# A change to a kernel

A Trainium2 kernel in raw Bass. Each change is traced through the code before it is run; then its result is given, and at the end why.

## The inputs

From the reference program:

~~~python
D_MODEL = 1024
BATCH = 1
SEQ = 256
DEPTH = 2
PLE_DIM = 256
SC_WIDTH = 512
SC_CONV = 3
GLA_HEADS = 4
GLA_DK = 64
GLA_DV = 128
GLA_GATE_RANK = 16
GLA_TAU = 16.0
GLA_CHUNK = 64
MLA_HEADS = 4
MLA_NOPE = 128
MLA_ROPE = 64
MLA_V = 128
MLA_Q_RANK = 256
MLA_KV_RANK = 128
ROPE_THETA = 10000.0
Q_BLOCK = 128
N_GROUPS = 8
EXPERTS_PER_GROUP = 8
N_EXPERTS = N_GROUPS * EXPERTS_PER_GROUP
TOP_K = 2
EXPERT_HIDDEN = 256
MOE_BLOCK = 128
DN_ALPHA = (2 * DEPTH) ** 0.25
DN_BETA = (8 * DEPTH) ** -0.25
LN_EPS = 1e-5
RMS_EPS = 1e-6
GLA_QK = GLA_HEADS * GLA_DK
GLA_VW = GLA_HEADS * GLA_DV
MLA_QK = MLA_NOPE + MLA_ROPE
MLA_VW = MLA_HEADS * MLA_V
IN_SPLIT_SIZES = (SC_WIDTH, SC_WIDTH, SC_WIDTH,
                  GLA_QK, GLA_QK, GLA_VW, GLA_GATE_RANK, GLA_VW,
                  MLA_Q_RANK, MLA_KV_RANK, MLA_ROPE,
                  D_MODEL, D_MODEL, D_MODEL)
BR_WIDTH = SC_WIDTH + GLA_VW + MLA_VW
kernel_name = "hybrid_conv_gla_mla_hmoe_deepnorm"
~~~

The reference program's inputs, by name, type and shape:

~~~text
x: float32 [1, 256, 1024]
p: float32 [2, 1, 256, 256]
positions: int32 [1, 256]
ln0_g: float32 [1024]
ln0_b: float32 [1024]
w_in: float32 [2, 1024, 6608]
w_conv: float32 [2, 3, 512]
w_gla_gate: float32 [2, 16, 256]
b_gla_gate: float32 [2, 256]
gla_norm_g: float32 [2, 128]
mla_q_norm_g: float32 [2, 256]
mla_kv_norm_g: float32 [2, 128]
w_uq: float32 [2, 256, 768]
w_ukv: float32 [2, 128, 1024]
w_br: float32 [2, 1536, 1024]
w_o: float32 [2, 1024, 1024]
ln1_g: float32 [2, 1024]
ln1_b: float32 [2, 1024]
w_grp: float32 [2, 1024, 8]
b_grp: float32 [2, 8]
w_exp: float32 [2, 1024, 8, 8]
b_exp: float32 [2, 8, 8]
w_gate: float32 [2, 64, 1024, 256]
w_up: float32 [2, 64, 1024, 256]
w_down: float32 [2, 64, 256, 1024]
ln2_g: float32 [2, 1024]
ln2_b: float32 [2, 1024]
w_ple_gate: float32 [2, 1024, 1024]
b_ple_gate: float32 [2, 1024]
w_ple_up: float32 [2, 256, 1024]
ln3_g: float32 [2, 1024]
ln3_b: float32 [2, 1024]
~~~

## The kernel

This version passes the check below. Parts that the changes do not touch are left out, as marked.

~~~python
from contextlib import ExitStack
import numpy as np
import concourse.bass as bass
from concourse import mybir
F32 = mybir.dt.float32
I32 = mybir.dt.int32
U32 = mybir.dt.uint32
ALU = mybir.AluOpType
ACT = mybir.ActivationFunctionType
AX = mybir.AxisListType
D, SEQ, DEPTH, PLE = 1024, 256, 2, 256
T, K = SEQ // 128, D // 128
SC, GH, DK, DV, LR, CH = 512, 4, 64, 128, 16, 64
TAU = 16.0
MH, NOPE, ROPE, MV, QR, KVR = 4, 128, 64, 128, 256, 128
# ... lines 16 to 26 left out
LAT = QR + KVR + ROPE
C_GATE = C_LAT + LAT
RING = 12
SLOT = 2048
GROUPS = NE // 4
# ... lines 32 to 40 stand in the diff
    JOBS += [f"gate_{_b}P", f"gate_{_b}Q", f"br_{_b}0", f"br_{_b}1"]
    if _b == "a":
        JOBS += ["ybT"]
JOBS += ["mT0_lo", "mT0_hi", "mT1_lo", "mT1_hi", "wo00", "wo01", "wo10", "wo11", "x1T0_lo", "x1T0_hi", "none", "none", "logit0", "x1T1_lo", "x1T1_hi", "none",
         "none", "rank", "none", "none", "none", "none", "acc0", "acc1"]
# ... lines 46 to 66 left out
    for L in range(DEPTH):
# ... lines 68 to 94 left out
def build(nc, a):
    ctx = ExitStack()
    with ctx:
        def sb(name, shape, dt=F32):
            return ctx.enter_context(nc.sbuf_tensor(name, shape, dt))
        def sem(name):
            return ctx.enter_context(nc.semaphore(name))
        ring = sb("ring", [128, RING, SLOT])
        x = sb("x", [128, T, D])
        xT = sb("xT", [128, K, SEQ])
        ident = sb("ident", [128, 128])
# ... lines 106 to 124 left out
        vecT = sb("vecT", [128, 65])
# ... lines 126 to 132 left out
        S = sb("scratch", [128, NS])
        used = [0]
        def area(n):
            o = used[0]
            used[0] += n
            assert used[0] <= NS, used[0]
            return o
        def v2(o, *dims):
            n = int(np.prod(dims))
            ap = S[:, o:o + n]
            if len(dims) == 1:
                return ap
            if len(dims) == 2:
                return ap.rearrange("p (a b) -> p a b", a=dims[0])
            if len(dims) == 3:
                return ap.rearrange("p (a b c) -> p a b c", a=dims[0], b=dims[1])
        oM = area(4096)
# ... lines 150 to 163 left out
        vg = v2(area(1024), T, 512)
        rs = v2(area(1024), T, GH, DV)
# ... lines 166 to 168 left out
        lat = v2(oL, T, LAT)
        cqT = v2(oL + 896, 2, SEQ)
        ckvT = v2(oL + 896 + 512, SEQ)
        pT0 = v2(oL, MH, SEQ)
        pT1 = v2(oL + 1024, MH, 128)
        vm = v2(area(1024), T, 512)
        oKr = area(512)
        krT = v2(oKr, 2, SEQ)
        qrT = v2(area(512), 2, SEQ)
        oS = area(1536)
        sc0 = v2(oS, MH, 128)
# ... lines 180 to 186 stand in the diff
        slot0 = NS - 9 * SLOT
        assert used[0] == slot0 + 8 * SLOT
        oQ = area(1024)
        qnT = v2(oQ, MH, SEQ)
        ycT = v2(oQ, MH, SEQ)
# ... lines 192 to 197 left out
        ln0rows = S[0:16, oK:oK + 128]
        yT = {"a": yaT, "b": ybT, "c": ycT}
        junk = v2(oE, 8, 128)
# ... lines 201 to 206 stand in the diff
        x1T = [xT[:, :, 0:128], pads[:, 0:1024].rearrange("p (k n) -> p k n", k=K)]
        gmask_f = qk[:, 0, 0:128]
        used[0] = 0
        Pw = [v2(area(256), T, 128) for _ in range(2)]
# ... lines 211 to 238 left out
        full = [sem(f"job_full{p}") for p in range(4)]
        free = [sem(f"job_free{p}") for p in range(4)]
        landed = [sem(f"landed{i}") for i in range(SLOTS)]
        over_landed = [sem(f"over_landed{i}") for i in range(SLOTS)]
        ring_free = sem("ring_free")
        x_ready = sem("x_ready")
        small = sem("small_loads")
        pre = [sem("first_x0"), sem("first_x1")]
        pre_pos, pre_vec = sem("first_positions"), sem("first_vec")
        x_begun = sem("x_begun")
        ln0_full, lnT_ready, xfinal = sem("ln0_full"), sem("lnT_ready"), sem("x_final")
        wgg_zero = sem("wgg_zero")
        inv_ready, pads_zero = sem("inv_ready"), sem("pads_zero")
        consts, ident_ready = sem("consts"), sem("ident_ready")
        dve_chain, act_chain = sem("dve_chain"), sem("act_chain")
        pool_chain = sem("pool_chain")
        ev = {n: sem(n) for n in (
            "lat_squares lat_normed kr_ready zabs_ready lnz_ready "
            "bcum_ready exps_ready gla_in_ready ktF_ready qr_ready "
# ... lines 258 to 265 stand in the diff
        sig_used, pgs_sig = sem("sig_used"), sem("ple_sigmoid")
        P_ready, gathered, xg_a, xg_d = sem("P_ready"), sem("gathered"), sem("xg_by_act"), sem("xg_by_dve")
        pwt_full, pwt_ready = sem("pwt_full"), sem("pwt_ready")
        h_full, silu_ready, h_ready = sem("h_full"), sem("silu_ready"), sem("h_ready")
        ht_full, ht_ready = sem("ht_full"), sem("ht_ready")
        y_full, y_ready, y_high = sem("y_full"), sem("y_ready"), sem("y_high")
        combined = sem("combined")
        out_done = sem("out_done")
        passed = sem("waits_passed")
        power_in, power_out = sem("power_in"), sem("power_out")
        eps_added, mixed = sem("eps_added"), sem("mixed")
        first_rank, second_logits, first_P = sem("first_rank"), sem("second_logits"), sem("first_P")
        gathered_low = sem("gathered_low")
        weights_ready = sem("weights_ready")
        def bank(p, i=0):
            return 2 * (p % 4) + i
        def job(name):
            n = JOBS.index(name)
            return n % 4, len([j for j in JOBS[n % 4:n:4] if j != "none"])
        def pair(name):
            p = job(name)[0]
            return ps[:, 2 * p:2 * p + 2, :].rearrange("p a b -> p (a b)")
        def half(name, i):
            return ps[:, 2 * job(name)[0] + i, :]
        def wait_full(eng, name, L):
            p, i = job(name)
            eng.wait_ge(full[p], L * JOBS_OF[p] + (i + 1))
        def wait_free(eng, name, L):
            p, i = job(name)
            eng.wait_ge(free[p], L * JOBS_OF[p] + (i + 1))
        def wait_read(eng, name, L):
            p, i = job(name)
            eng.wait_ge(free[p], L * JOBS_OF[p] + (i + 2))
# ... lines 299 to 307 left out
        def unit(name, L):
            return slot_ap(PLAN[L]["slots"][unit_pos(name)])
        def wait_unit(eng, name, L):
            q = unit_pos(name)
            eng.wait_ge(landed[PLAN[L]["slots"][q]], 16 * PLAN[L]["land"][q])
# ... lines 313 to 317 left out
        def once(eng, name, L):
            eng.wait_ge(ev[name], L + 1)
# ... lines 320 to 324 left out
            def link(self, ins):
                self.c += 1
                ins.then_inc(self.s, 1)
                self.eng.wait_ge(self.s, self.base + self.c)
        def xT_turn(L, rnd, t):
            return 6 * L + 2 * rnd + t + 1
        def power(L, what, t=0):
# ... lines 332 to 335 left out
        def _(sp):
# ... lines 337 to 382 left out
            for L in range(DEPTH):
                for q, name in enumerate(UNITS):
# ... lines 385 to 397 left out
                    elif name.startswith("gate_"):
                        c0 = C_GATE + D * BROW[name[5]] + 512 * int(name[6])
# ... lines 400 to 485 left out
        def _(pool):
# ... lines 487 to 494 left out
            pool.memset(ident[:, :], 0.0).then_inc(pool_chain, 1)
# ... lines 496 to 541 left out
        def _(pe):
            mm = pe.matmul
            def start_job(name, L):
# ... lines 545 to 551 stand in the diff
                per = nk // len(units)
                w = [unit(un, L).rearrange("p (k n) -> p k n", k=per) for un in units]
                out = pair(name)
                for m in range(4):
                    for k in range(nk):
                        ins = mm(out[:, m * SEQ:m * SEQ + SEQ], w[k // per][:, k % per, m * 128:m * 128 + 128],
                                 rhs[:, k, :], start=(k == 0), stop=(k == nk - 1))
# ... lines 559 to 565 stand in the diff
                        wait_unit(pe, un, L)
                    start_job(name, L)
                w = [unit(un, L)[:, 0:4 * ncols].rearrange("p (k n) -> p k n", k=4) for un in units]
                for k in range(K):
                    ins = mm(half(name, t)[:, 0:ncols], xT[:, k, 128 * t:128 * t + 128], w[k // 4][:, k % 4, :],
                             start=(k == 0), stop=(k == K - 1))
                    if k == 0:
                        flush(ins)
                if t == T - 1:
                    end_job(name, ins)
                    pe_release(len(units))
            def tm(name, units, L, ncols):
                for t in range(T):
                    tm_tile(name, units, L, ncols, t)
            pending = [0]
            def pe_release(n):
                pending[0] += n
            def flush(ins):
# ... lines 584 to 589 stand in the diff
            def transposes_of_x(prefix, rnd, L, t):
                for n, part in enumerate(("lo", "hi")):
                    name = f"{prefix}{t}_{part}"
# ... lines 593 to 602 left out
            def wait_xT(prefix, L, t):
                for part in ("lo", "hi"):
                    wait_read(pe, f"{prefix}{t}_{part}", L)
# ... lines 606 to 621 left out
            pe.transpose(ps[:, 6, 0:16], ln0rows, ident[0:16, 0:16]).then_inc(ln0_full, 1)
# ... lines 623 to 625 left out
            keep_clock(ps[:, 7, :].rearrange("p (a n) -> p a n", a=4), IDLE["first xT"])
            for L in range(DEPTH):
                wait_xT("xT", L, 0)
# ... lines 629 to 641 stand in the diff
                start_job("glr", L)
                wl = wlr.rearrange("p k n -> p (k n)")
                for k in range(K):
                    j, n = k % 4, (LR if k == K - 1 else 32)
                    ins = mm(pair("glr")[32 * j:32 * j + n, 0:SEQ], wl[:, LR * k:LR * k + n], xT[:, k, :],
# ... lines 647 to 650 left out
                wait_read(pe, "glr", L)
# ... lines 652 to 664 left out
                once(pe, "kr_ready", L)
                start_job("krT", L)
                for i in range(2):
                    for t in range(T):
# ... lines 669 to 675 stand in the diff
                wuq = unit("uq", L)[:, 0:2 * MH * (NOPE + ROPE)].rearrange("p (k h n) -> p k h n", k=2, h=MH)
                first = True
                for h in range(MH):
# ... lines 679 to 732 left out
                def scores(name, t, nkeys):
                    start_job(name, L)
                    for h in range(MH):
# ... lines 736 to 738 left out
                        ins = mm(pair(name)[:, o:o + nkeys], qrT[:, h // 2, 128 * t:128 * t + 128],
                                 krT[:, h % 2, 0:nkeys], start=False, stop=True)
                    end_job(name, ins)
                for n in ("qn", "kn", "qrT", "krT"):
# ... lines 743 to 749 stand in the diff
                        p0, t = 64 * (c % 2), c // 2
                        for i in range(2):
                            ins = mm(half(name, c % 2)[:, i * 256:i * 256 + 256], kt[p0:p0 + 64, t, i, :],
                                     vg[p0:p0 + 64, t, i * 256:i * 256 + 256], start=True, stop=True)
                    end_job(name, ins)
# ... lines 755 to 762 stand in the diff
                for h in range(MH):
                    ins = pe.transpose(pair("pT0")[:, h * SEQ:h * SEQ + 128], sc0[:, h, :], ident[:, :])
                    if h == 0:
                        flush(ins)
# ... lines 767 to 772 left out
                wait_read(pe, "AT", L)
                wait_read(pe, "kv2", L)
                start_job("glao", L)
                for t in range(T):
                    for h in range(GH):
                        o = half("glao", t)[:, h * 128:h * 128 + 128]
                        ins = mm(o, ATm[:, t, h, :], vg[:, t, h * 128:h * 128 + 128], start=True, stop=True,
                                 skip_group_check=True)
                        for cc in range(2):
                            c = 2 * t + cc
                            if c:
                                ins = mm(o[64 * cc:64 * cc + 64, :], qpad[:, h, 64 * c:64 * c + 64],
# ... lines 785 to 790 stand in the diff
                start_job("yc", L)
                for h in range(MH):
                    o = h * SEQ
                    ins = mm(pair("yc")[:, o:o + SEQ], vm[:, 0, h * 128:h * 128 + 128], pT0[:, h, :],
# ... lines 795 to 800 left out
                def yb_transposes():
                    wait_read(pe, "glao", L)
                    start_job("ybT", L)
                    for h in range(GH):
                        for t in range(T):
                            o = h * SEQ + t * 128
                            ins = pe.transpose(pair("ybT")[:, o:o + 128], rs[:, t, h, :], ident[:, :])
# ... lines 808 to 852 stand in the diff
                    w = unit(f"wbr_{b}{h}", L).rearrange("p (k n) -> p k n", k=4)
                    if h == 0:
# ... lines 855 to 874 left out
                for n, b in enumerate(BRANCHES):
# ... lines 876 to 878 left out
                    else:
                        wait_read(pe, {"b": "ybT", "c": "yc"}[b], L)
# ... lines 881 to 919 left out
                def rank_of_first_tile():
# ... lines 921 to 924 left out
                    mm(r[:, NE:3 * NE], ones[:, :], asg[:, 0, :].unsqueeze(1).to_broadcast([128, 2, NE]),
                       start=False, stop=False, skip_group_check=True).then_inc(first_rank, 1)
# ... lines 927 to 971 left out
                end_job("rank", mm(r[:, 2 * NE:3 * NE], ones[:, :], asg[:, 1, :], start=False, stop=True,
                                   skip_group_check=True))
                pe_release(1)
                begin_acc(1).then_inc(ev["acc_begun"], 1)
# ... lines 976 to 1061 left out
                def section(s0, ends):
                    c0 = L * ALLG + s0
# ... lines 1064 to 1090 left out
                    if ends:
                        pe.wait_ge(pwt_ready, c0 + MID)
# ... lines 1093 to 1143 left out
        def _(act):
            ch = Chain(act, act_chain)
            link = ch.link
            def done(name, ins):
                ins.then_inc(free[job(name)[0]], 1)
            def copy_out(name, L, dst, src):
                wait_full(act, name, L)
                done(name, act.copy(dst, src))
# ... lines 1152 to 1169 left out
            act.wait_ge(ev["ang_ready"], 1)
            act.activation(sin[:, :, :], sin[:, :, :], ACT.Sin)
            act.activation(cos[:, :, :], cos[:, :, :], ACT.Sin).then_inc(ev["cs_ready"], 1)
# ... lines 1173 to 1178 stand in the diff
                                   accum_out=st[:, 2 * t:2 * t + 1])
# ... lines 1180 to 1188 stand in the diff
                ins = act.copy(qk[:, 2:4, :].rearrange("p a n -> p (a n)"), half("gqk", 1))
                done("gqk", ins)
                once(act, "lat_squares", L)
                copy_out("glr", L, glrT, pair("glr")[:, 0:SEQ])
                once(act, "zabs_ready", L)
                link(act.activation(za, za, ACT.Exp, scale=-1.0))
                act.activation(za, za, ACT.Ln, bias=1.0).then_inc(ev["lnz_ready"], 1)
                wait_read(act, "vecT", L)
                wait_full(act, "latT", L)
# ... lines 1198 to 1204 left out
                act.activation(E2, bcum, ACT.Exp, scale=-1.0 / TAU)
                for i in range(2):
                    for c in range(4):
# ... lines 1208 to 1214 stand in the diff
                copy_out("qrT", L, qrT.rearrange("p a n -> p (a n)"), pair("qrT")[:, 0:512])
                for t, sct in ((0, sc0), (1, sc1)):
                    once(act, f"max{t}_ready", L)
                    for h in range(MH):
                        ins = act.activation(sct[:, h, :], sct[:, h, :], ACT.Exp, scale=SCALE,
# ... lines 1220 to 1228 stand in the diff
                        i = 40 + 4 * t + h
                        ins = act.activation(junk_o[:, 4 * t + h, :], half("glao", t)[:, h * 128:h * 128 + 128], ACT.Square,
                                             scale=DV ** -0.5, accum_out=st[:, i:i + 1])
                ins.then_inc(ev["o_squares"], 1)
                copy_out("yc", L, ycT.rearrange("p a n -> p (a n)"), pair("yc"))
                for n, b in enumerate(BRANCHES):
                    wait_full(act, f"gate_{b}P", L)
# ... lines 1236 to 1245 left out
                act.mul(alpha_ident, ident[:, :], ALPHA).then_inc(ev["alpha_ready"], 1)
# ... lines 1247 to 1259 left out
                permuted(0, 0, K).then_inc(ev["xp0_ready"], 1)
# ... lines 1261 to 1266 left out
                ins.then_inc(ev["gexp_ready"], 1)
                once(act, "dtop_ready", L)
                act.activation(rt[:, :, 19:20], rt[:, :, 18:19], ACT.Exp).then_inc(ev["etop_ready"], 1)
                act.wait_ge(second_logits, L + 1)
                permuted(1, 0, 4).then_inc(ev["xp_ready"], 1)
                permuted(1, 4, K).then_inc(ev["xp_high_ready"], 1)
                def take_gather(c):
                    act.wait_ge(gathered_low, c)
                    act.copy(xgT[:, 0:4, :].rearrange("p k n -> p (k n)"), ps[:, 0, :]).then_inc(xg_a, 1)
                def take_silu(c):
                    act.wait_ge(h_full, c)
                    act.activation(silu, ps[:, 2, 0:256], ACT.Silu).then_inc(silu_ready, 1)
                def take_hidden(c):
                    act.wait_ge(ht_full, c)
                    act.copy(hT.rearrange("p c n -> p (c n)"), ps[:, 3, 0:256]).then_inc(ht_ready, 1)
                def take_down(c):
                    act.wait_ge(y_full, c)
                    act.copy(ysb[:, 0:512], ps[:, 0, :]).then_inc(y_ready, 1)
                def section(s0):
                    c0 = L * ALLG + s0
# ... lines 1287 to 1323 left out
        def _(dve):
            ch = Chain(dve, dve_chain)
            link = ch.link
            def done(name, ins):
                ins.then_inc(free[job(name)[0]], 1)
            def signal(name, ins):
                ins.then_inc(ev[name], 1)
            def alone_inc(s_):
                dve.sem_inc(s_, 1)
# ... lines 1333 to 1336 left out
            def normalise_x(src, L, what, t):
                dve.wait_ge(power_out, power(L, what, t))
                dve.tensor_scalar(x[:, t, :], src[:, t, :], mv[:, t, 0:1], rstd[:, t:t + 1],
                                  ALU.subtract, ALU.mult).then_inc(x_ready, 1)
# ... lines 1341 to 1378 left out
            c1 = 6.28125
# ... lines 1380 to 1388 left out
            signal("ang_ready", ins)
            for L in range(DEPTH):
                xT_high("xT", L, 1, lnT)
                wait_ln3(dve, L)
# ... lines 1393 to 1398 stand in the diff
                done("lat", ins)
                wait_read(dve, "lat", L)
                dve.wait_ge(ev["cs_ready"], 1)
# ... lines 1402 to 1413 left out
                signal("kr_ready", ins)
                dve.wait_ge(power_out, power(L, "lat"))
                for t in range(T):
                    dve.tensor_scalar(lat[:, t, 0:QR], lat[:, t, 0:QR], st[:, 4 + 2 * t:5 + 2 * t], None, ALU.mult)
# ... lines 1418 to 1423 stand in the diff
                wait_full(dve, "z", L)
                for i in range(2):
                    ins = dve.tensor_scalar(zb[:, i, :], pair("z")[:, i * SEQ:i * SEQ + SEQ], vecT[:, 12 + i:13 + i],
                                            None, ALU.add)
                done("z", ins)
                wait_read(dve, "z", L)
# ... lines 1430 to 1435 stand in the diff
                    for c in range(4):
                        o = slice(64 * c, 64 * c + 64)
                        ins = dve.tensor_tensor_scan(bcum[:, i, o], ones[:, 0:64], zb[:, i, o], 0.0, ALU.mult, ALU.add)
                link(ins)
# ... lines 1440 to 1445 stand in the diff
                signal("router_sums_ready", dve.tensor_reduce(router_sums[:, NLG:2 * NLG], wr.rearrange("p k n -> p n k"),
                                                              AX.X, ALU.add))
                once(dve, "exps_ready", L)
                wait_read(dve, "gqk", L)
                ins = dve.tensor_tensor(ktF, qk[:, 2:4, :], E3, ALU.mult)
                signal("ktF_ready", ins)
                dve.tensor_tensor(ke, qk[:, 2:4, :], E2, ALU.mult)
                for h in range(GH):
# ... lines 1454 to 1459 stand in the diff
                    q1, q2 = qv[:, t, :, 0:32], qv[:, t, :, 32:64]
                    cb = cos[:, t, :].unsqueeze(1).to_broadcast([128, MH, 32])
# ... lines 1462 to 1467 left out
                wait_read(dve, "qr", L)
# ... lines 1469 to 1471 left out
                wait_full(dve, "vv", L)
                ins = dve.tensor_copy(vm.rearrange("p a n -> p (a n)"), pair("vv"))
                done("vv", ins)
                wait_full(dve, "ktT", L)
                dve.tensor_copy(kt.rearrange("p t i n -> p (t i n)"), pair("ktT")[:, 0:512])
                sums = half("ktT", 1)
                dve.tensor_tensor(br, br, sums[:, 0:NLG], ALU.add)
# ... lines 1479 to 1484 stand in the diff
                                          gmask[:, :].unsqueeze(1).to_broadcast([128, T * GH, 128]),
                                          pair("AT").rearrange("p (a n) -> p a n", n=128))
                done("AT", ins)
# ... lines 1488 to 1505 left out
                wait_read(dve, "qrT", L)
                mask_and_max(0, "sc0", sc0, 128)
                kvp = [half("kv0", 0), half("kv0", 1), half("kv2", 0)]
                wait_full(dve, "kv0", L)
                link(dve.tensor_copy(St[:, 0, :, :].rearrange("p i n -> p (i n)"), kvp[0]))
                for c in (1, 2):
                    if c == 2:
                        wait_full(dve, "kv2", L)
# ... lines 1514 to 1517 left out
                    if c == 1:
                        done("kv0", ins)
                        wait_read(dve, "kv0", L)
                    else:
# ... lines 1522 to 1531 stand in the diff
                    else:
                        dve.tensor_tensor(xs[2], x11, x21, ALU.subtract)
                        ins = dve.tensor_tensor(xs[3], x12, xs[1], ALU.subtract)
                    ins.then_inc(xs_ready, 1)
                    dve.wait_ge(xs_ready, 2 * L + (1 if first else 2))
                def weight_sum(n, b, i):
                    g = 3 * L + n
                    w11, w12, w21, w22 = (unit(f"gate_{b}{j}", L) for j in ("00", "10", "01", "11"))
                    t2 = ws[b]
                    if i == 0:
                        wait_unit(dve, f"gate_{b}10", L)
                        wait_unit(dve, f"gate_{b}11", L)
                        ins = dve.tensor_tensor(w12, w22, w12, ALU.subtract)
                    elif i == 1:
                        wait_unit(dve, f"gate_{b}00", L)
                        ins = dve.tensor_tensor(t2, w12, w11, ALU.add)
                    elif i == 2:
                        ins = dve.tensor_tensor(w11, w22, t2, ALU.subtract)
                    else:
                        wait_unit(dve, f"gate_{b}01", L)
# ... lines 1552 to 1566 stand in the diff
                for tap in (1, 0):
                    for i in range(4):
                        ins = dve.scalar_tensor_tensor(ac[:, i, :], u[:, i, tap:SEQ + tap],
                                                       vecT[:, 4 * tap + i:4 * tap + i + 1], ac[:, i, :],
                                                       ALU.mult, ALU.add)
                    link(ins)
                wait_read(dve, "ab", L)
# ... lines 1574 to 1580 stand in the diff
                wait_full(dve, "glao", L)
                for t in range(T):
                    for h in range(GH):
                        ins = dve.scalar_tensor_tensor(rs[:, t, h, :], half("glao", t)[:, h * 128:h * 128 + 128],
# ... lines 1585 to 1592 left out
                def wait_product(n, i):
                    dve.wait_ge(product_full, 5 * (3 * L + n) + i)
                for n, b in enumerate(BRANCHES):
# ... lines 1596 to 1603 left out
                    wait_full(dve, f"gate_{b}P", L)
# ... lines 1605 to 1615 left out
                    wait_full(dve, f"gate_{b}Q", L)
                    ins = dve.tensor_tensor(u2, u2, pd, ALU.add)
                    done(f"gate_{b}Q", ins)
                    wait_read(dve, f"gate_{b}Q", L)
# ... lines 1620 to 1648 left out
                def centre_and_gain(t):
                    wait_unit(dve, "ln1", L)
                    for part in ("lo", "hi"):
                        wait_full(dve, f"x1T{t}_{part}", L)
                    dve.wait_ge(power_in, 6 * L + t + 3)
                    dve.scalar_tensor_tensor(x[:, t, :], x[:, t, :], mv[:, t, 0:1], rows_of("ln1", L)[:, 0, :],
                                             ALU.subtract, ALU.mult).then_inc(x_ready, 1)
# ... lines 1656 to 1798 left out
                def section(s0, m0):
                    c0 = L * ALLG + s0
# ... lines 1801 to 1845 left out
                with dve.Else():
# ... lines 1847 to 1850 left out
                    dve.sem_inc(ev["table_ready"], 1)
# ... lines 1852 to 1860 left out
                for t in range(T):
# ... lines 1862 to 1866 left out
                    dve.sem_inc(free[job(f"acc{t}")[0]], 1)
# ... lines 1868 to 1923 left out
~~~

## The check

Each version is built for the chip and then run in the instruction-level simulator with its race detector on. The run must end, and the outputs must be finite and agree with the reference within bounds. A version can fail by a data race, a semaphore race, a deadlock, NaN or inf, wrong values, a read of memory that it has not written, or a refusal by the build. The simulator fills memory that was never written with NaN and refuses most reads of bytes that still belong to an earlier tile.

## Change 1, to the kernel above

~~~diff
--- before.py
+++ after.py
@@ -32,9 +32,9 @@
 OVER = 16
 ALLG = GROUPS + OVER // 4
 ROUND = 2
-JOBS = ["xT0_lo", "xT0_hi", "xT1_lo", "xT1_hi", "lat", "gr", "gqk", "vecT", "glr", "z", "latT", "krT", "gv", "qn",
-        "qr", "kn", "vv", "ktT", "ab", "qrT", "AT", "sc0", "kv0", "kv2", "sc1", "ac", "ax", "pT0", "pT1", "glao",
-        "yc"]
+JOBS = ["xT0_lo", "xT0_hi", "xT1_lo", "xT1_hi", "lat", "grP", "gqk", "vecT", "glr", "z", "latT", "krT", "gvQ",
+        "gvR", "qn", "qr", "kn", "vv", "ktT", "ab", "qrT", "AT", "sc0", "kv0", "kv2", "sc1", "cxP", "cxQ", "pT0", "pT1",
+        "glao", "uT", "yc", "none", "none"]
 BRANCHES = ("a", "c", "b")
 BROW = {"a": 0, "b": 1, "c": 2}
 for _b in BRANCHES:
@@ -180,7 +180,8 @@
         sc1 = v2(oS + 512, MH, SEQ)
         qr = v2(oS, T, MH, ROPE)
         rope_tmp = [v2(oS + 512 + 256 * i, T, MH, ROPE // 2) for i in range(4)]
-        yaT = v2(area(1024), 4, SEQ)
+        oYa = area(1024)
+        yaT = v2(oYa, 4, SEQ)
         oAc = area(1024)
         ac = v2(oAc, 4, SEQ)
         u = v2(area(4 * (SEQ + 2)), 4, SEQ + 2)
@@ -201,6 +202,11 @@
         junk_o = v2(oSt, 8, 128)
         xs = [v2(oE + 512 * i, 4, 128) for i in range(2)] + [v2(oKt + 512 * i, 4, 128) for i in range(2)]
         ws = {b: v2(oM if b == "a" else oKr, SLOT) for b in BRANCHES}
+        xs_rv = [v2(oQ + 512 * i, 4, 128) for i in range(4)]
+        xs_cx = [v2(o, 4, 128) for o in (oM + 2048, oM + 2560, oM + 3072, oAc)]
+        t1_rv, t1_cx = v2(oYa, SLOT), v2(oM, SLOT)
+        cx_u = v2(oM + 3584, 512)
+        cx = v2(oAc, T, 512)
         glrT = za[:, 0, :]
         router_sums = v2(oAc, 2 * NLG)
         wr_bias = v2(oAc + 2 * NLG, K, NLG)
@@ -258,8 +264,12 @@
             "ya_ready max0_ready exp0_ready "
             "soft0_ready max1_ready exp1_ready soft1_ready o_squares "
             "xp0_ready xp_ready xp_high_ready gmax_ready gexp_ready dtop_ready etop_ready asg0_ready asg_ready over_ready table_ready "
-            "alpha_ready acc_begun router_sums_ready cs_ready ang_ready").split()}
+            "alpha_ready acc_begun router_sums_ready "
+            "xs_rv_ready ws_rv_ready first_rv first_r rs_ready vg_ready silu_ready_rs "
+            "xs_cx_ready ws_cx_ready t2_cx_ready t4_cx_ready u_ready cs_ready ang_ready").split()}
         ws_ready, xs_ready = sem("weight_sums"), sem("x_sums")
+        rv_full, rv_read = sem("rv_products"), sem("rv_products_read")
+        cx_full, cx_read = sem("cx_products"), sem("cx_products_read")
         product_full, product_read = sem("product_full"), sem("product_read")
         sig_ready = sem("sig_ready")
         gate_summed, merged_ready = sem("gate_summed"), sem("merged_ready")
@@ -545,7 +555,7 @@
                 wait_free(pe, name, L)
             def end_job(name, ins):
                 ins.then_inc(full[job(name)[0]], 1)
-            def fm(name, units, L, nk=K, rhs=None, m_of=None):
+            def fm(name, units, L, nk=K, rhs=None, release=True):
                 for un in units:
                     wait_unit(pe, un, L)
                 start_job(name, L)
@@ -559,7 +569,8 @@
                         if m == 0 and k == 0:
                             flush(ins)
                 end_job(name, ins)
-                pe_release(len(units))
+                if release:
+                    pe_release(len(units))
             def tm_tile(name, units, L, ncols, t):
                 if t == 0:
                     for un in units:
@@ -584,6 +595,19 @@
                 if pending[0]:
                     ins.then_inc(ring_free, pending[0])
                     pending[0] = 0
+            def product(out, lhsT, rhs, more=False, signal=None):
+                for k in range(4):
+                    ins = mm(out, lhsT[:, k, :], rhs[:, k, :], start=(k == 0 and not more), stop=(k == 3),
+                             skip_group_check=True)
+                    if k == 0:
+                        flush(ins)
+                if signal is not None:
+                    ins.then_inc(signal, 1)
+                return ins
+            def quarters(name, L):
+                return [unit(f"{name}{i}", L).rearrange("p (k n) -> p k n", k=4) for i in range(2)]
+            def blocks(ap):
+                return ap.rearrange("p (k n) -> p k n", k=4)
             def keep_clock(out, n):
                 for _ in range(n):
                     mm(out, ident[:, :], ident[:, :].unsqueeze(1).to_broadcast([128, out.shape[1], 128]), start=True, stop=True)
@@ -629,13 +653,19 @@
                 tm_tile("lat", ("lat0", "lat1"), L, LAT, 0)
                 pe_release(2 if L else 0)
                 transposes_of_x("xT", 0, L, 1)
-                tm_tile("gr", ("gr0", "gr1"), L, 512, 0)
+                x11, x12, x22 = xT[:, 0:4, 0:128], xT[:, 4:8, 0:128], xT[:, 4:8, 128:256]
+                r0, r1 = quarters("gr", L)
+                v0, v1 = quarters("gv", L)
+                wait_unit(pe, "gr0", L)
+                start_job("grP", L)
+                product(half("grP", 0), x11, r0)
+                wait_unit(pe, "gr1", L)
+                end_job("grP", product(half("grP", 1), x12, r1))
                 wait_xT("xT", L, 1)
                 tm_tile("lat", ("lat0", "lat1"), L, LAT, 1)
                 pe.wait_ge(xfinal, xT_turn(L, 0, 1))
                 pe_release(1)
-                tm_tile("gr", ("gr0", "gr1"), L, 512, 1)
-                fm("gqk", ("gqk0", "gqk1"), L, rhs=xT)
+                fm("gqk", ("gqk0", "gqk1"), L, rhs=xT, release=False)
                 pe.wait_ge(small, L * (16 * SMALL_LOADS) + 16 * SMALL_LOADS)
                 start_job("vecT", L)
                 end_job("vecT", pe.transpose(pair("vecT")[:, 0:65], vec[:, :], ident[0:65, 0:65]))
@@ -669,7 +699,19 @@
                         o = i * SEQ + t * 128
                         ins = pe.transpose(pair("krT")[:, o:o + 128], krp[:, t, i, :], ident[:, :])
                 end_job("krT", ins)
-                tm("gv", ("gv0", "gv1"), L, 512)
+                once(pe, "xs_rv_ready", L)
+                once(pe, "ws_rv_ready", L)
+                start_job("gvQ", L)
+                product(half("gvQ", 0), xs_rv[0], blocks(t1_rv), False, rv_full)
+                product(half("gvQ", 1), xs_rv[2], v0, False, rv_full)
+                start_job("gvR", L)
+                end_job("gvR", product(half("gvR", 0), xs_rv[1], r0))
+                pe_release(1)
+                pe.wait_ge(rv_read, 2 * L + 1)
+                product(half("gvQ", 0), xs_rv[3], v1, True, rv_full)
+                pe.wait_ge(rv_read, 2 * L + 2)
+                end_job("gvQ", product(half("gvQ", 1), x22, r1, True))
+                pe_release(5)
                 wait_read(pe, "latT", L)
                 wait_unit(pe, "uq", L)
                 start_job("qn", L)
@@ -743,7 +785,7 @@
                     wait_read(pe, n, L)
                 scores("sc0", 0, 128)
                 wait_read(pe, "ktT", L)
-                wait_read(pe, "gv", L)
+                once(pe, "vg_ready", L)
                 def increments(name, chunks):
                     start_job(name, L)
                     for c in chunks:
@@ -755,8 +797,28 @@
                 increments("kv0", (0, 1))
                 increments("kv2", (2,))
                 scores("sc1", 1, SEQ)
-                fm("ac", ("ac0", "ac1"), L, rhs=xT)
-                fm("ax", ("ax0", "ax1"), L, rhs=xT)
+                c0, c1 = quarters("ac", L)
+                x0, x1 = quarters("ax", L)
+                wait_unit(pe, "ac0", L)
+                start_job("cxP", L)
+                product(half("cxP", 0), x11, c0, False, cx_full)
+                once(pe, "xs_cx_ready", L)
+                once(pe, "ws_cx_ready", L)
+                start_job("cxQ", L)
+                product(half("cxQ", 0), xs_cx[0], blocks(t1_cx), False, cx_full)
+                product(half("cxQ", 1), xs_cx[2], x0, False, cx_full)
+                wait_unit(pe, "ac1", L)
+                pe.wait_ge(cx_read, 3 * L + 1)
+                product(half("cxP", 0), x12, c1, True, cx_full)
+                once(pe, "t2_cx_ready", L)
+                end_job("cxP", product(half("cxP", 1), xs_cx[1], c0))
+                pe.wait_ge(cx_read, 3 * L + 2)
+                product(half("cxQ", 0), xs_cx[3], x1, True, cx_full)
+                once(pe, "t4_cx_ready", L)
+                pe_release(1)
+                pe.wait_ge(cx_read, 3 * L + 3)
+                end_job("cxQ", product(half("cxQ", 1), x22, c1, True))
+                pe_release(3)
                 once(pe, "soft0_ready", L)
                 once(pe, "soft1_ready", L)
                 start_job("pT0", L)
@@ -785,6 +847,13 @@
                                          St[:, c - 1, h // 2, (h % 2) * 128:(h % 2) * 128 + 128],
                                          start=False, stop=True, skip_group_check=True)
                 end_job("glao", ins)
+                once(pe, "u_ready", L)
+                start_job("uT", L)
+                for i in range(4):
+                    for t in range(T):
+                        o = i * SEQ + t * 128
+                        ins = pe.transpose(pair("uT")[:, o:o + 128], cx[:, t, 128 * i:128 * i + 128], ident[:, :])
+                end_job("uT", ins)
                 wait_read(pe, "pT0", L)
                 wait_read(pe, "pT1", L)
                 wait_read(pe, "vv", L)
@@ -808,45 +877,34 @@
                             if h == 0 and t == 0:
                                 flush(ins)
                     end_job("ybT", ins)
-                def product(out, lhsT, rhs, more=False, signal=True):
-                    for k in range(4):
-                        ins = mm(out, lhsT[:, k, :], rhs[:, k, :], start=(k == 0 and not more), stop=(k == 3),
-                                 skip_group_check=True)
-                        if k == 0:
-                            flush(ins)
-                    if signal:
-                        ins.then_inc(product_full, 1)
-                    return ins
                 def gate(n, b):
                     g = 3 * L + n
-                    x11, x12 = xT[:, 0:4, 0:128], xT[:, 4:8, 0:128]
-                    x22 = xT[:, 4:8, 128:256]
                     w11, t3, w21, w22 = (unit(f"gate_{b}{i}", L).rearrange("p (k n) -> p k n", k=4)
                                          for i in ("00", "10", "01", "11"))
                     t1, t2, t4 = w11, ws[b].rearrange("p (k n) -> p k n", k=4), w21
                     wait_unit(pe, f"gate_{b}00", L)
                     start_job(f"gate_{b}P", L)
-                    product(half(f"gate_{b}P", 0), x11, w11)
+                    product(half(f"gate_{b}P", 0), x11, w11, False, product_full)
                     pe.wait_ge(xs_ready, 2 * L + 1)
                     pe.wait_ge(ws_ready, 4 * g + 2)
-                    product(half(f"gate_{b}P", 1), xs[1], t2)
+                    product(half(f"gate_{b}P", 1), xs[1], t2, False, product_full)
                     wait_unit(pe, f"gate_{b}01", L)
                     pe.wait_ge(product_read, 3 * g + 1)
-                    end_job(f"gate_{b}P", product(half(f"gate_{b}P", 0), x12, w21, True, False))
+                    end_job(f"gate_{b}P", product(half(f"gate_{b}P", 0), x12, w21, True))
                     start_job(f"gate_{b}Q", L)
                     pe.wait_ge(ws_ready, 4 * g + 3)
-                    product(half(f"gate_{b}Q", 0), xs[0], t1)
+                    product(half(f"gate_{b}Q", 0), xs[0], t1, False, product_full)
                     pe_release(1)
                     pe.wait_ge(xs_ready, 2 * L + 2)
-                    product(half(f"gate_{b}Q", 1), xs[2], t3)
+                    product(half(f"gate_{b}Q", 1), xs[2], t3, False, product_full)
                     pe_release(1)
                     wait_unit(pe, f"gate_{b}11", L)
                     pe.wait_ge(product_read, 3 * g + 2)
-                    product(half(f"gate_{b}Q", 0), xs[3], w22, True)
+                    product(half(f"gate_{b}Q", 0), xs[3], w22, True, product_full)
                     pe_release(1)
                     pe.wait_ge(ws_ready, 4 * g + 4)
                     pe.wait_ge(product_read, 3 * g + 3)
-                    end_job(f"gate_{b}Q", product(half(f"gate_{b}Q", 1), x22, t4, True, False))
+                    end_job(f"gate_{b}Q", product(half(f"gate_{b}Q", 1), x22, t4, True))
                     pe_release(1)
                 def branch(b, t, h):
                     wait_unit(pe, f"wbr_{b}{h}", L)
@@ -1173,6 +1231,8 @@
             for L in range(DEPTH):
                 if L:
                     xT_low("xT", L, 1, lnT)
+                wait_full(act, "grP", L)
+                act.copy(rs[:, 1, :, :].rearrange("p h n -> p (h n)"), half("grP", 0)).then_inc(ev["first_rv"], 1)
                 wait_read(act, "lat", L)
                 for t in range(T):
                     act.activation(junk[:, 3 * t:3 * t + 2, :].rearrange("p a n -> p (a n)"), lat[:, t, 0:QR], ACT.Square, scale=QR ** -0.5,
@@ -1180,9 +1240,6 @@
                     ins = act.activation(junk[:, 3 * t + 2, :], lat[:, t, QR:QR + KVR], ACT.Square, scale=KVR ** -0.5,
                                          accum_out=st[:, 2 * t + 1:2 * t + 2])
                 ins.then_inc(ev["lat_squares"], 1)
-                wait_full(act, "gr", L)
-                ins = act.activation(rs.rearrange("p t h n -> p (t h n)"), pair("gr"), ACT.Silu)
-                done("gr", ins)
                 wait_full(act, "gqk", L)
                 act.wait_ge(consts, 1)
                 act.mul(qk[:, 0:2, :].rearrange("p a n -> p (a n)"), half("gqk", 0), DK ** -0.5)
@@ -1208,7 +1265,6 @@
                         ins = act.activation(E3[:, i, 64 * c:64 * c + 64], bcum[:, i, 64 * c:64 * c + 64], ACT.Exp,
                                              scale=-1.0 / TAU, bias=st[:, 8 + 4 * i + c:9 + 4 * i + c])
                 ins.then_inc(ev["exps_ready"], 1)
-                copy_out("gv", L, vg.rearrange("p a n -> p (a n)"), pair("gv"))
                 copy_out("qn", L, qnT.rearrange("p a n -> p (a n)"), pair("qn"))
                 copy_out("kn", L, knT.rearrange("p a n -> p (a n)"), pair("kn"))
                 copy_out("ab", L, yaT.rearrange("p a n -> p (a n)"), pair("ab"))
@@ -1220,9 +1276,13 @@
                                              bias=st[:, 24 + 4 * t + h:25 + 4 * t + h],
                                              accum_out=st[:, 32 + 4 * t + h:33 + 4 * t + h])
                     ins.then_inc(ev[f"exp{t}_ready"], 1)
-                copy_out("ac", L, ac.rearrange("p a n -> p (a n)"), pair("ac"))
+                once(act, "rs_ready", L)
+                once(act, "first_r", L)
+                flat = rs.rearrange("p t h n -> p (t h n)")
+                act.activation(flat, flat, ACT.Silu).then_inc(ev["silu_ready_rs"], 1)
                 copy_out("pT0", L, pT0.rearrange("p a n -> p (a n)"), pair("pT0"))
                 copy_out("pT1", L, pT1.rearrange("p a n -> p (a n)"), pair("pT1")[:, 0:512])
+                copy_out("uT", L, u[:, :, 2:SEQ + 2], pair("uT").rearrange("p (a n) -> p a n", a=4))
                 wait_full(act, "glao", L)
                 for t in range(T):
                     for h in range(GH):
@@ -1393,6 +1453,23 @@
                 for t in range(T):
                     gain_and_bias(rows_ln3(L), L, 0, t)
                 link(dve.memset(u[:, :, 0:2], 0.0))
+                x11, x12 = xT[:, 0:4, 0:128], xT[:, 4:8, 0:128]
+                x21, x22 = xT[:, 0:4, 128:256], xT[:, 4:8, 128:256]
+                def all_x_sums(out, name):
+                    link(dve.tensor_tensor(out[0], x21, x22, ALU.add))
+                    link(dve.tensor_tensor(out[1], out[0], x11, ALU.subtract))
+                    link(dve.tensor_tensor(out[2], x11, x21, ALU.subtract))
+                    signal(name, dve.tensor_tensor(out[3], x12, out[1], ALU.subtract))
+                for part in ("xT0_lo", "xT1_lo", "xT0_hi", "xT1_hi"):
+                    wait_read(dve, part, L)
+                all_x_sums(xs_rv, "xs_rv_ready")
+                rs_t = [rs[:, t, :, :].rearrange("p h n -> p (h n)") for t in range(T)]
+                once(dve, "first_rv", L)
+                wait_full(dve, "grP", L)
+                ins = dve.tensor_tensor(rs_t[0], rs_t[1], half("grP", 1), ALU.add)
+                ins.then_inc(ev["first_r"], 1)
+                once(dve, "first_r", L)
+                alone_inc(free[job("grP")[0]])
                 wait_full(dve, "lat", L)
                 for t in range(T):
                     ins = dve.tensor_copy(lat[:, t, :], half("lat", t)[:, 0:LAT])
@@ -1418,6 +1495,20 @@
                     ins = dve.tensor_scalar(lat[:, t, QR:QR + KVR], lat[:, t, QR:QR + KVR],
                                             st[:, 5 + 2 * t:6 + 2 * t], None, ALU.mult)
                 signal("lat_normed", ins)
+                r0, r1, v0, v1 = (unit(n_, L) for n_ in ("gr0", "gr1", "gv0", "gv1"))
+                wait_unit(dve, "gr0", L)
+                wait_unit(dve, "gv0", L)
+                link(dve.tensor_tensor(t1_rv, v0, r0, ALU.subtract))
+                wait_unit(dve, "gv1", L)
+                link(dve.tensor_tensor(v0, v1, v0, ALU.subtract))
+                link(dve.tensor_tensor(r0, v1, t1_rv, ALU.subtract))
+                wait_unit(dve, "gr1", L)
+                signal("ws_rv_ready", dve.tensor_tensor(r1, r1, r0, ALU.subtract))
+                def rv_wait(i):
+                    dve.wait_ge(rv_full, 3 * L + i)
+                def rv_taken(i, ins):
+                    ins.then_inc(rv_read, 1)
+                    dve.wait_ge(rv_read, 2 * L + i)
                 wait_full(dve, "vecT", L)
                 done("vecT", dve.tensor_copy(vecT[:, :], pair("vecT")[:, 0:65]))
                 wait_read(dve, "vecT", L)
@@ -1430,6 +1521,8 @@
                 link(dve.tensor_scalar(za, zb, -1.0, None, ALU.mult))
                 ins = dve.tensor_tensor(za, za, zb, ALU.max)
                 signal("zabs_ready", ins)
+                rv_wait(1)
+                rv_taken(1, dve.tensor_tensor(vg[:, 1, :], rs_t[1], half("gvQ", 0), ALU.add))
                 once(dve, "lnz_ready", L)
                 link(dve.scalar_tensor_tensor(zb, zb, 0.0, za, ALU.min, ALU.subtract))
                 for i in range(2):
@@ -1440,6 +1533,8 @@
                 last = bcum.rearrange("p i (c n) -> p i c n", c=4)[:, :, :, 63]
                 ins = dve.tensor_scalar(st[:, 8:16].rearrange("p (i c) -> p i c", i=2), last, 1.0 / TAU, None, ALU.mult)
                 signal("bcum_ready", ins)
+                rv_wait(2)
+                rv_taken(2, dve.tensor_tensor(vg[:, 1, :], vg[:, 1, :], half("gvQ", 1), ALU.add))
                 link(dve.tensor_tensor(wr_bias, wr, vecT[:, 25:33].unsqueeze(2).to_broadcast([128, K, NLG]), ALU.mult))
                 dve.tensor_reduce(router_sums[:, 0:NLG], wr_bias.rearrange("p k n -> p n k"), AX.X, ALU.add)
                 link(dve.tensor_tensor(wr, wr, vecT[:, 17:25].unsqueeze(2).to_broadcast([128, K, NLG]), ALU.mult))
@@ -1454,6 +1549,17 @@
                     o = slice(64 * (h % 2), 64 * (h % 2) + 64)
                     ins = dve.tensor_tensor(qpad[o, h, :], qk[o, h // 2, :], E1[o, h // 2, :], ALU.mult)
                 signal("gla_in_ready", ins)
+                wait_full(dve, "gvR", L)
+                dve.tensor_tensor(vg[:, 1, :], vg[:, 1, :], half("gvR", 0), ALU.add)
+                link(dve.tensor_tensor(rs_t[1], rs_t[1], half("gvR", 0), ALU.add))
+                alone_inc(free[job("gvR")[0]])
+                rv_wait(3)
+                signal("vg_ready", dve.tensor_tensor(vg[:, 0, :], rs_t[1], half("gvQ", 0), ALU.add))
+                wait_full(dve, "gvQ", L)
+                signal("rs_ready", dve.tensor_tensor(rs_t[1], rs_t[1], half("gvQ", 1), ALU.add))
+                once(dve, "vg_ready", L)
+                once(dve, "rs_ready", L)
+                alone_inc(free[job("gvQ")[0]])
                 wait_full(dve, "qr", L)
                 qv = ps[:, bank(job("qr")[0]):bank(job("qr")[0]) + 2, 0:MH * ROPE].rearrange("p t (h n) -> p t h n", h=MH)
                 for t in range(T):
@@ -1479,6 +1585,19 @@
                 ins = dve.scalar_tensor_tensor(wr, sums[:, NLG:2 * NLG].unsqueeze(1).to_broadcast([128, K, NLG]),
                                                -1.0 / D, wr, ALU.mult, ALU.add)
                 done("ktT", ins)
+                wait_read(dve, "ktT", L)
+                c0, c1, x0, x1 = (unit(n_, L) for n_ in ("ac0", "ac1", "ax0", "ax1"))
+                all_x_sums(xs_cx, "xs_cx_ready")
+                wait_unit(dve, "ac0", L)
+                wait_unit(dve, "ax0", L)
+                link(dve.tensor_tensor(t1_cx, x0, c0, ALU.subtract))
+                wait_unit(dve, "ax1", L)
+                signal("ws_cx_ready", dve.tensor_tensor(x0, x1, x0, ALU.subtract))
+                def cx_wait(i):
+                    dve.wait_ge(cx_full, 5 * L + i)
+                def cx_taken(i, ins):
+                    ins.then_inc(cx_read, 1)
+                    dve.wait_ge(cx_read, 3 * L + i)
                 wait_full(dve, "AT", L)
                 alone(dve)
                 ins = dve.copy_predicated(ATm.rearrange("p t h n -> p (t h) n"),
@@ -1522,10 +1641,16 @@
                         done("kv2", ins)
                 normalise(0, sc0, 128)
                 mask_and_max(1, "sc1", sc1, SEQ)
+                cx_wait(1)
+                cx_taken(1, dve.tensor_copy(cx_u, half("cxP", 0)))
                 normalise(1, sc1, SEQ)
+                cx_wait(2)
+                cx_taken(2, dve.tensor_tensor(cx[:, 1, :], cx_u, half("cxQ", 0), ALU.add))
+                signal("t2_cx_ready", dve.tensor_tensor(c0, x1, t1_cx, ALU.subtract))
+                once(dve, "t2_cx_ready", L)
+                cx_wait(3)
+                cx_taken(3, dve.tensor_tensor(cx[:, 1, :], cx[:, 1, :], half("cxQ", 1), ALU.add))
                 def x_sums(first):
-                    x11, x12 = xT[:, 0:4, 0:128], xT[:, 4:8, 0:128]
-                    x21, x22 = xT[:, 0:4, 128:256], xT[:, 4:8, 128:256]
                     if first:
                         link(dve.tensor_tensor(xs[0], x21, x22, ALU.add))
                         ins = dve.tensor_tensor(xs[1], xs[0], x11, ALU.subtract)
@@ -1552,15 +1677,24 @@
                         ins = dve.tensor_tensor(w21, w21, t2, ALU.subtract)
                     ins.then_inc(ws_ready, 1)
                     dve.wait_ge(ws_ready, 4 * g + i + 1)
-                wait_read(dve, "ktT", L)
                 weight_sum(0, "a", 0)
+                cx_wait(4)
+                wait_unit(dve, "ac1", L)
+                signal("t4_cx_ready", dve.tensor_tensor(c1, c1, c0, ALU.subtract))
+                wait_full(dve, "cxP", L)
+                dve.tensor_tensor(cx[:, 1, :], cx[:, 1, :], half("cxP", 1), ALU.add)
+                link(dve.tensor_tensor(cx_u, cx_u, half("cxP", 1), ALU.add))
                 weight_sum(0, "a", 1)
+                cx_wait(5)
+                link(dve.tensor_tensor(cx[:, 0, :], cx_u, half("cxQ", 0), ALU.add))
+                link(dve.tensor_tensor(cx[:, 0, :], cx[:, 0, :], half("cxP", 0), ALU.mult))
+                alone_inc(free[job("cxP")[0]])
+                wait_full(dve, "cxQ", L)
+                link(dve.tensor_tensor(cx_u, cx_u, half("cxQ", 1), ALU.add))
+                alone_inc(free[job("cxQ")[0]])
+                signal("u_ready", dve.tensor_tensor(cx[:, 1, :], cx[:, 1, :], cx_u, ALU.mult))
                 x_sums(True)
-                wait_read(dve, "ac", L)
-                wait_full(dve, "ax", L)
-                ins = dve.tensor_tensor(u[:, :, 2:SEQ + 2], ac, pair("ax").rearrange("p (a n) -> p a n", a=4), ALU.mult)
-                done("ax", ins)
-                wait_read(dve, "ax", L)
+                wait_read(dve, "uT", L)
                 for i in range(4):
                     ins = dve.tensor_scalar(ac[:, i, :], u[:, i, 2:SEQ + 2], vecT[:, 8 + i:9 + i], None, ALU.mult)
                 link(ins)
@@ -1574,7 +1708,7 @@
                 signal("ya_ready", dve.tensor_tensor(yaT, yaT, ac, ALU.mult))
                 wait_full(dve, "glao", L)
                 x_sums(False)
-                wait_read(dve, "gr", L)
+                once(dve, "silu_ready_rs", L)
                 link(dve.tensor_tensor(rs.rearrange("p t h n -> p (t h) n"), rs.rearrange("p t h n -> p (t h) n"),
                                        gnorm[:, :].unsqueeze(1).to_broadcast([128, T * GH, DV]), ALU.mult))
                 dve.wait_ge(power_out, power(L, "o"))
~~~

### Trace

1. The hunks in order.
- JOBS: gr, gv, ac, ax become grP, gvQ, gvR, cxP, cxQ, uT, plus two "none".
- Scratch views: xs_rv at oQ (2048 columns), t1_rv at oYa (2048), t1_cx at oM, xs_cx at oM+2048/2560/3072 and oAc, cx_u at oM+3584, cx at oAc.
- New events, and rv_full, rv_read, cx_full, cx_read.
- PE: `fm` gains `release`. `product`, `quarters`, `blocks` are shared. grP replaces the gr tiles, seven-product forms replace gv and ac/ax, and uT transposes are added. gate passes product_full explicitly.
- ACT: copies the first product into rs, loses the gr, gv and ac drains, applies Silu in place, drains uT.
- DVE: operand sums, weight sums, drains, products into cx.

2. Job numbering. The prefix grew from 31 to 35 names, so gate_aP stays at 35 % 4 = 3. The four columns are:
- p0: xT0_lo, lat, glr, gvQ, kn, qrT, kv2, pT0, yc.
- p1: xT0_hi, grP, z, gvR, vv, AT, sc1, pT1, none.
- p2: xT1_lo, gqk, latT, qn, ktT, sc0, cxP, glao, none.
- p3: xT1_hi, vecT, krT, qr, ab, kv0, cxQ, uT.
`job` skips "none" in its counts, and "none" already existed later in the list. Each new job gets exactly one `free` increment: grP, gvR, gvQ, cxP, cxQ by `alone_inc`, uT by `copy_out`.

3. Is the r/v algebra right? With A=[x11 x12; x21 x22], B=[r0 v0; r1 v1], the sums are S1=x21+x22, S2=S1-x11, S3=x11-x21, S4=x12-S2. DVE makes t1=v0-r0, v0:=v1-v0, r0:=v1-t1, r1:=r1-r0, the last being minus T4.
- rs0 = P1+P2.
- vg1 = P1+P5+P7+P6.
- rs1 becomes P1+P6; vg0 adds the bank holding P5+P3; rs1 adds P7-P4.
These are C11, C22, C12, C21, all correct.

4. Are r0 and r1 changed under grP? DVE passes `wait_full(dve, "grP", L)` before any weight sum, and that increment follows both raw products. v0 is first read by PE after `once(pe, "ws_rv_ready", L)`. v1 is raw, but DVE waited for gv1 before the same signal.

5. rv counts at L=1. rv_full gets 3 a layer (P5, P7, P3), and DVE waits for 4, 5, 6. rv_read gets 2, and PE waits for 3, 4. The second write of gvQ half 0 follows `rv_read, 2 * L + 1`, that of half 1 follows +2, so no read and write share a bank. Each half is its own bank. The Trainium skill's PSUM page says a first matmul clears bits only over its own bank, so the start in half 1 leaves half 0's bits set and the start=False products add.

6. xs_rv spans oQ to oQ+2048, beyond the 1024 of qnT; ln0rows at oK may lie there. DVE writes it after all four xT parts are read, and those transposes stand behind PE's ln0rows transpose in PE order. ACT writes qnT and knT only after the qn and kn jobs, which stand behind every gvQ/gvR product. t1_rv runs over yaT and oAc, where wr_bias lands later; the wr_bias write follows `rv_wait(2)`, after PE has consumed t1_rv.

7. Same-engine dependences on DVE. rs_t[1] += gvR is linked before vg0 reads it. The vg1 += gvR write precedes that linked instruction in the FIFO. `once(dve, "vg_ready")` and `once(dve, "rs_ready")` precede the release of gvQ. ACT's Silu waits for both rs_ready and first_r, so both halves are written; DVE's gain waits for silu_ready_rs.

8. Ring release. gr, gqk and gv owe 2+2+2; now 1 after gvR and 5 at the end. The single one is flushed on the next product's first matmul, after r0's last read. Up to eight units from lat0 are live against RING=12. UNITS is left out, so their exact order is unseen.

9. Does the rv part deadlock? PE stops at xs_rv and ws_rv after krT. DVE's sums need drained xT parts, grP and landed units; kr_ready and lat_normed come earlier on DVE. `rv_wait(1)` follows z, which PE issued before. `rv_wait(2)` needs P7, which has no read-back wait. ACT's exps need bcum_ready, signalled before `rv_wait(2)`. kn waits for gvQ free, which comes after gla_in_ready and needs nothing from kn. No cycle.

10. The cx part. cx_u=P1, cx1=P1+P5+P7, c0 becomes T2 after the wait for P5, and c1 becomes -T4 after `cx_wait(4)`, the last read of raw c1. Then P6 is added to both, cx0=U2+(P5+P3) times P1+P2, cx_u=U2+P7-P4, cx1 times cx_u. Correct. Five cx_full increments (P1, P5, P7, P2, P3) and three cx_read match the 5L and 3L bases.

11. cx[:,0,:] lies on xs_cx[3]. Its write follows `cx_wait(5)`, signalled by the very product that reads xs_cx[3]. cx[:,1,:] is at oAc+512, disjoint from it. ws["a"] at oM lies on t1_cx; `weight_sum(0, "a", 1)` comes after the P5 wait and DVE's own last read. router_sums at oAc was read by PE before ktT filled, and the xs_cx sums come after `wait_read(dve, "ktT", L)`.

12. Bank checks. The second write of cxP half 0 waits for cx_read 3L+1, cxQ half 0 for 3L+2, cxQ half 1 for 3L+3. cxP half 1 is another bank. DVE's final read of cxP half 0 comes after `wait_full` on cxP.

13. Could DVE's wait for gate_a10 and gate_a11 before t4_cx_ready close a cycle with the ring? ac0 is released only after t4. Unreleased then are ac0, ac1, ax0, ax1, since earlier debts are flushed before cxP's first matmul. Eight of twelve places remain for four gate units. The unit order is left out; nothing printed shows a cycle.

14. PE then needs soft0 and soft1, signalled by DVE's normalise calls before t4. glao needs cxP free and uT needs cxQ free, both given by DVE without needing glao. ACT copies pT0, pT1, then uT, matching PE order apart from glao, which ACT takes afterwards. DVE waits for uT before overwriting oAc with ac, and ACT's copy follows PE's transposes of cx. gate_aQ now waits for yc, which ACT drains after the squares of glao; neither depends on a gate.

15. Operand rules: every DVE instruction has at most one PSUM input, ACT reads PSUM, PE writes PSUM. Names such as c1 in the DVE block are rebound after the angle code that used the constant. What else lives in oM+2048 to oM+4096 during AT is defined in left-out lines; the printed lines show no conflict.

16. Weighing up. No fault was followed to an end. The riskiest new access is cx[:,0,:] over xs_cx[3], closed by `cx_wait(5)`; the remaining doubt is the unseen layout of oM's upper half, and after that the unit order in the ring. The forecast is that the version should pass.

Verdict before the run: it passes the check (chance of passing: 73 in 100).

### Result

The version passed the check. It also gave the right result on a Trainium2 chip.

## Why change 1 passed

A near version failed with a data race:

~~~text
RaceCondition: Single-core race (core 0)
WRITE(ring) without proper synchronization with prior op READ(ring) which is DVE instruction #137, but this WRITE is only synchronized with DVE instructions through #134. The current op is SDMA packets on HWDGE queue of SP (qSPDynamicHW) engines 0,1,2,3,4,5,6,7,8,9,10,11,12,13,14,15 (#42 on engine 0).
Prior Instruction I-7341 : DVE TensorTensor wait:S[landed1]>=32 out=[dt.float32@ring_set+2048:[[24576, 128], [1, 2048]]] in=[dt.float32@ring_set+2048:[[24576, 128], [1, 2048]], dt.float32@ring_set:[[24576, 128], [1, 2048]]] op=AluOpType.subtract  update:S[t4_cx_ready]++1
[cut]
~~~

From that version to this one:

~~~diff
--- before.py
+++ after.py
@@ -813,8 +813,8 @@
                 once(pe, "t2_cx_ready", L)
                 end_job("cxP", product(half("cxP", 1), xs_cx[1], c0))
-                pe_release(1)
                 pe.wait_ge(cx_read, 3 * L + 2)
                 product(half("cxQ", 0), xs_cx[3], x1, True, cx_full)
                 once(pe, "t4_cx_ready", L)
+                pe_release(1)
                 pe.wait_ge(cx_read, 3 * L + 3)
                 end_job("cxQ", product(half("cxQ", 1), x22, c1, True))
~~~

The easiest place to break is the reuse of ac0's ring space. Its bytes, `c0`, have two late readers: the PE product `product(half("cxP", 1), xs_cx[1], c0)` and, with no order between the two, DVE's `signal("t4_cx_ready", dve.tensor_tensor(c1, c1, c0, ALU.subtract))`. `pe_release` only adds to `pending`; `flush` puts the `ring_free` increment on the first matmul of the next product. In this version `once(pe, "t4_cx_ready", L)` stands before `pe_release(1)`, so the increment rides on the last cxQ product, which PE issues only after DVE has finished with `c0`.

The near version released before the `xs_cx[3]` product. PE there had waited for `cx_read` at `3 * L + 2` and for `t2_cx_ready`; the latter is the later of the two on DVE, and it still stands before the third cx drain, `weight_sum(0, "a", 0)` and the T4 subtraction. The message fits: DVE #137 is the TensorTensor subtract that updates `t4_cx_ready`, reads ring offsets 2048 and 0, and the SDMA write was ordered with DVE only through #134. Offset 0 is `c0`, likely the bytes overwritten, since one unit was released and the destination is not printed.

The deciding rule comes from the code and the message: a slot is free only after its last reader on every engine. The chip run of this version was right; the near version on a chip is not run.

The trace in hindsight. The forecast was right. The deciding fact stands in step 13, "ac0 is released only after t4", but it served a deadlock question; the race it prevents was never tested as one, and step 16 ranked cx[:,0,:] over xs_cx[3] riskiest instead. Step 8 did make that test for the rv release. The counts of steps 2, 5 and 10 recount correctly: 35 names before gate_aP, three `rv_full` and two `rv_read`, five `cx_full` and three `cx_read` per layer. Steps 8 and 13 rested on the unseen order of UNITS, steps 6, 11 and 15 partly on left-out layout or reads. The pass settles these doubts for the simulator, and the chip gave the right result.

To carry over. When a change makes a second engine read or rewrite ring units in place, check that the matmul which carries the deferred `ring_free` increment is issued after a wait for that engine's last access to the released unit.
